# A change to a kernel

A Trainium2 kernel in Tile. Each change is traced through the code before it is run; then its result is given, and at the end why.

## The inputs

From the reference program:

~~~python
D_MODEL = 1024
BATCH = 1
SEQ = 512
DEPTH = 2
GLA_HEADS = 4
GLA_DK = D_MODEL // 2 // GLA_HEADS
GLA_DV = D_MODEL // GLA_HEADS
GLA_GATE_RANK = 16
GLA_TAU = 16.0
GLA_CHUNK = 64
NSA_HEADS = 16
NSA_GROUPS = 4
NSA_HPG = NSA_HEADS // NSA_GROUPS
NSA_HEAD_DIM = D_MODEL // NSA_HEADS
CMP_BLOCK = 32
CMP_STRIDE = 16
CMP_HIDDEN = 256
SLC_BLOCK = 64
SLC_TOP_N = 16
WINDOW = 512
Q_BLOCK = 128
ROPE_THETA = 500000.0
ROT_DIM = NSA_HEAD_DIM // 4
N_EXPERTS = 16
N_EXPERT_GROUPS = 4
EXPERTS_PER_GROUP = N_EXPERTS // N_EXPERT_GROUPS
TOP_K = 2
D_FF_EXPERT = D_MODEL // 4
DN_ALPHA = (2 * DEPTH) ** 0.25
DN_BETA = (8 * DEPTH) ** -0.25
LN_EPS = 1e-5
NEG = -1e30
BIG = 1e30
N_GLA_LAYERS = (DEPTH + 1) // 2
N_NSA_LAYERS = DEPTH // 2
GLA_IN = 2 * GLA_HEADS * GLA_DK + 2 * GLA_HEADS * GLA_DV + GLA_GATE_RANK
NSA_IN = NSA_HEADS * NSA_HEAD_DIM + 6 * NSA_GROUPS * NSA_HEAD_DIM + 3 * NSA_HEADS
kernel_name = 'hybrid_gla_nsa_moe_deepnorm'
_drawn_inputs = setup_inputs
def setup_inputs(seed: int = 0) -> dict:
    key = jax.random.key(seed)
    ks = jax.random.split(key, 20)
    f32 = jnp.float32
    def nrm(k, shape, scale):
        return jax.random.normal(k, shape, f32) * scale
    D = D_MODEL
    nG, nN = N_GLA_LAYERS, N_NSA_LAYERS
    cmp_in = CMP_BLOCK * NSA_HEAD_DIM
    return {
        'x': nrm(ks[0], (BATCH, SEQ, D), 1.0),
        'gla_w_in': nrm(ks[1], (nG, D, GLA_IN), D ** -0.5),
        'gla_w_gate_up': nrm(ks[2], (nG, GLA_GATE_RANK, GLA_HEADS * GLA_DK), GLA_GATE_RANK ** -0.5),
        'gla_b_gate': nrm(ks[3], (nG, GLA_HEADS * GLA_DK), 0.1),
        'gla_norm_g': 1.0 + nrm(ks[4], (nG, GLA_DV), 0.02),
        'gla_w_out': nrm(ks[5], (nG, GLA_HEADS * GLA_DV, D), DN_BETA * (GLA_HEADS * GLA_DV) ** -0.5),
        'nsa_w_in': nrm(ks[6], (nN, D, NSA_IN), D ** -0.5),
        'nsa_w_cmp_k1': nrm(ks[7], (nN, cmp_in, CMP_HIDDEN), cmp_in ** -0.5),
        'nsa_w_cmp_k2': nrm(ks[8], (nN, CMP_HIDDEN, NSA_HEAD_DIM), CMP_HIDDEN ** -0.5),
        'nsa_w_cmp_v1': nrm(ks[9], (nN, cmp_in, CMP_HIDDEN), cmp_in ** -0.5),
        'nsa_w_cmp_v2': nrm(ks[10], (nN, CMP_HIDDEN, NSA_HEAD_DIM), CMP_HIDDEN ** -0.5),
        'nsa_cmp_pe': nrm(ks[11], (nN, CMP_BLOCK, NSA_HEAD_DIM), 0.1),
        'nsa_w_out': nrm(ks[12], (nN, NSA_HEADS * NSA_HEAD_DIM, D), DN_BETA * (NSA_HEADS * NSA_HEAD_DIM) ** -0.5),
        'moe_w_router': nrm(ks[13], (D, N_EXPERTS), D ** -0.5),
        'moe_b_router': nrm(ks[14], (N_EXPERTS,), 0.01),
        'moe_w_gate': nrm(ks[15], (DEPTH, N_EXPERTS, D, D_FF_EXPERT), D ** -0.5),
        'moe_w_up': nrm(ks[16], (DEPTH, N_EXPERTS, D, D_FF_EXPERT), D ** -0.5),
        'moe_w_down': nrm(ks[17], (DEPTH, N_EXPERTS, D_FF_EXPERT, D), DN_BETA * D_FF_EXPERT ** -0.5),
        'ln_g': 1.0 + nrm(ks[18], (DEPTH, 2, D), 0.02),
        'ln_b': nrm(ks[19], (DEPTH, 2, D), 0.02),
    }
def setup_inputs(seed=0):
    import zlib
    import numpy as np
    out = dict(_drawn_inputs(seed))
    spreads = {}
    factors = {'gla_norm_g': 4.232, 'nsa_cmp_pe': 5.331}
    for name, (base, spread) in spreads.items():
        noise = np.random.default_rng([zlib.crc32(name.encode()), seed]).standard_normal(out[name].shape)
        drawn = base * np.exp(spread * noise) if base else spread * noise
        out[name] = __import__('jax').numpy.asarray(drawn.astype(out[name].dtype))
    for name, factor in factors.items():
        out[name] = (out[name] * factor).astype(out[name].dtype)
    return out
~~~

## The kernel

This version passes the check below. Parts that the changes do not touch are left out, as marked.

~~~python
import math
from contextlib import ExitStack, contextmanager
import concourse.bass as bass
import concourse.tile as tile
from concourse import mybir
from concourse._compat import with_exitstack
from concourse.masks import make_identity
F32 = mybir.dt.float32
F16 = mybir.dt.float16
BF16 = mybir.dt.bfloat16
I32 = mybir.dt.int32
U8 = mybir.dt.uint8
AF = mybir.ActivationFunctionType
OP = mybir.AluOpType
AX = mybir.AxisListType
P = 128
D = 1024
KT = 8
NT = 4
S = 512
WS = 64.0
IWS = 1.0 / WS
ALPHA = 4 ** 0.25
EPS = 1e-5
NE = 16
CAP = 96
SLOTS = NE * CAP
GTOP = 16.0
PUMP = 5
NSA_FIRST = (4, 6, 8, 0)
WCH = 2
NB = 12
NST = 3
NHL = dict(l=4, a=3)
RING = "aaallll"
HS = 16.0
NEG = -1e30
class Trunk:
    def __init__(self, ctx, tc, a, out):
        self.ctx, self.tc, self.nc, self.a, self.out = ctx, tc, tc.nc, a, out
        pool = lambda name, bufs, **kw: ctx.enter_context(tc.tile_pool(name=name, bufs=bufs, **kw))
        self.cst = pool("cst", 1)
        self.wp = pool("wp", 1)
        self.xp = pool("xp", 1)
        self.ps = pool("ps", 8, space=bass.MemoryType.PSUM)
        self.dr = pool("dr", 1, space=bass.MemoryType.DRAM)
        self.ph, self.big, self.na2 = None, None, 0
        self.hl, self.ring, self.unit = dict(l=self.wp), False, 0
        self.queue, self.lazy = [], []
        self.consts()
    @contextmanager
    def phase(self, name, na2=0):
        old = self.ph, self.big, self.na2
        with self.tc.tile_pool(name=name, bufs=1, reuse_waits="tile") as p:
            self.ph = p
            if na2:
                self.big, self.na2 = p, na2
            yield
        self.ph, self.big, self.na2 = old
    def later(self, *fns):
        self.queue.extend(fns)
    def pump(self, n=None):
        for _ in range(len(self.queue)):
            self.queue.pop(0)()
        n = len(self.lazy) if n is None else min(n, len(self.lazy))
        for _ in range(n):
            self.lazy.pop(0)()
    def drain(self):
        while self.queue or self.lazy:
            self.pump()
    def const(self, shape, dt, name):
        return self.cst.tile(shape, dt, name=name, tag=name)
    def bank(self, dt=F32):
        return self.ps.tile([P, 512] if dt == F32 else [P, 1024], dt, name="bank", tag="bank")
    def xtile(self, name):
        return self.xp.tile([P, D], F32, name=name, tag="x", bufs=5)
    def A2(self, name="A2"):
        return self.big.tile([P, D], F32, name=name, tag="A2", bufs=self.na2)
    def row(self, name):
        return self.xp.tile([P, D], F32, name=name, tag="T", bufs=5)
    def xt_tile(self, name="xt"):
        return self.xp.tile([P, 2, KT, P], F16, name=name, tag="T", bufs=5)
    def tmp(self, shape, dt, tag, bufs=2):
        return self.ph.tile(shape, dt, name=tag, tag=tag, bufs=bufs)
    def consts(self):
        nc, a = self.nc, self.a
        self.identf = self.const([P, P], F32, "identf")
        make_identity(nc, self.identf)
        self.ident = self.const([P, P], F16, "ident")
        nc.vector.tensor_copy(self.ident, self.identf)
        self.small = {}
    def load_small(self, group, pool):
        src = self.a["small_" + group]
        sm = pool.tile(list(src.shape), F32, name="small_" + group, tag="small_" + group)
        self.nc.sync.dma_start(sm, src)
        o = 0
        for name, n in SMALL[group]:
            self.small[name] = sm[:, o:o + n]
            o += n
    def bcast(self, name, row, n, pool=None, tag=None):
        t = (pool or self.cst).tile([P, n], F32, name=tag or name, tag=tag or name)
        self.nc.sync.dma_start(t, bass.AP(tensor=row.tensor, offset=row.offset, ap=[[0, P], [1, n]]))
        return t
    def ln_params(self, i):
        r = []
        for n in ("lng", "lnb"):
            row = self.a[n][i:i + 1]
            t = self.xp.tile([P, D], F32, name=n, tag="ln", bufs=2)
            self.nc.sync.dma_start(t, bass.AP(tensor=row.tensor, offset=row.offset, ap=[[0, P], [1, D]]))
            r.append(t)
        return r
    def fetch(self, src, slot=None, eng=None, spare=False):
        if slot is None:
            slot = RING[self.unit % len(RING)] if self.ring else "l"
            self.unit += 1
        if spare:
            st = self.wb.tile([P, 2048], F32, name="wsu", tag="wsu", bufs=NST)
        else:
            st = self.wp.tile([P, 2048], F32, name="wst", tag="wst", bufs=NST)
        (eng or self.nc.sync).dma_start(st, src)
        return st, slot
    def split(self, unit, after=()):
        nc = self.nc
        st, slot = unit
        hl = self.hl[slot].tile([P, 2, 2048], F16, name="wh" + slot, tag="wh" + slot, bufs=NHL[slot])
        with self.behind(*after):
            for c in range(WCH):
                s = slice(c * 2048 // WCH, (c + 1) * 2048 // WCH)
                nc.scalar.activation(hl[:, 0, s], st[:, s], AF.Copy, scale=WS)
                nc.vector.scalar_tensor_tensor(hl[:, 1, s], st[:, s], WS, hl[:, 0, s], op0=OP.mult, op1=OP.subtract)
        return hl[:, 0], hl[:, 1]
    def load_unit(self, src, after=(), slot=None, eng=None, spare=False):
        return self.split(self.fetch(src, slot, eng, spare), after)
    def load_expert(self, e, after=()):
        if e < NE:
            self.W[e] = [self.load_unit(self.a["moe"][self.layer, e, i], after, spare=e > 0 and e % 2 == 0) for i in range(3)]
    def moe_ahead(self, layer):
        self.layer, self.unit, self.ring, self.W = layer, 0, True, {}
        self.load_expert(0)
    @contextmanager
    def behind(self, *ins):
        with ExitStack() as order:
            for i in ins:
                if i is not None:
                    order.enter_context(self.tc.issue_after(i.ins))
            yield
    def split_small(self, src, n, name, pool):
        nc = self.nc
        scale = WS
        hl = pool.tile([P, 2, n], F16, name=name, tag=name)
        nc.scalar.activation(hl[:, 0], src, AF.Copy, scale=scale)
        nc.vector.scalar_tensor_tensor(hl[:, 1], src, scale, hl[:, 0], op0=OP.mult, op1=OP.subtract)
        return hl
    def hilo(self, hi, lo, src):
        self.nc.scalar.activation(hi, src, AF.Copy)
        self.nc.vector.tensor_sub(lo, src, hi)
    def mm3(self, out, terms, hi, lo):
        nc = self.nc
        n = len(terms)
        for i, (l, r) in enumerate(terms):
            nc.tensor.matmul(out, hi(l), hi(r), start=(i == 0), stop=False)
            nc.tensor.matmul(out, hi(l), lo(r), start=False, stop=False)
            nc.tensor.matmul(out, lo(l), hi(r), start=False, stop=(i == n - 1))
    def proj_stationary(self, w, c0, xT):
        nc = self.nc
        ps = self.bank()
        for k in range(KT):
            s = slice(k * 256 + c0, k * 256 + c0 + P)
            nc.tensor.matmul(ps, w[0][:, s], xT[0][:, k, :], start=(k == 0), stop=False)
            nc.tensor.matmul(ps, w[0][:, s], xT[1][:, k, :], start=False, stop=False)
            nc.tensor.matmul(ps, w[1][:, s], xT[0][:, k, :], start=False, stop=(k == KT - 1))
        return ps
    def proj_moving(self, out, w, xt):
        nc = self.nc
        for k in range(KT):
            s = slice(k * 256, (k + 1) * 256)
            nc.tensor.matmul(out, xt[0][:, k], w[0][:, s], start=(k == 0), stop=False)
            nc.tensor.matmul(out, xt[0][:, k], w[1][:, s], start=False, stop=False)
            nc.tensor.matmul(out, xt[1][:, k], w[0][:, s], start=False, stop=(k == KT - 1))
    def load_x(self):
        nc, a = self.nc, self.a
        xT = [self.ph.tile([P, KT, S], F16, name=f"xT{i}", tag="xT", bufs=2) for i in range(2)]
        for k in range(0, KT, 2):
            st = self.wp.tile([P, 2048], F32, name="wst", tag="wst", bufs=NST)
            v = st[:, :1024].rearrange("p (k t) -> p k t", k=2)
            nc.sync.dma_start(st[:, :1024], a["xT"][:, k * S:(k + 2) * S])
            self.hilo(xT[0][:, k:k + 2, :], xT[1][:, k:k + 2, :], v)
        return xT
    def load_x_rows(self):
        self.x = []
        for t in range(NT):
            self.x.append(self.xtile(f"x{t}"))
            self.nc.sync.dma_start(self.x[t], self.a["x"][t * P:(t + 1) * P, :])
    def transpose_split(self, src, name):
        nc = self.nc
        xt = self.xt_tile(name)
        for half in range(2):
            ps = self.bank()
            for j in range(4):
                k = half * 4 + j
                nc.tensor.transpose(ps[:, j * P:(j + 1) * P], src[:, k * P:(k + 1) * P], self.identf)
            v = ps.rearrange("p (k t) -> p k t", k=4)
            self.hilo(xt[:, 0, half * 4:half * 4 + 4], xt[:, 1, half * 4:half * 4 + 4], v)
        return [xt[:, 0], xt[:, 1]]
    def rsqrt(self, v, n, name):
        nc = self.nc
        t = self.tmp([P, 3, n], F32, "rsq" + name, 2)
        y, u = t[:, 0], t[:, 1]
        nc.vector.tensor_scalar(u.bitcast(I32), v.bitcast(I32), 1, None, op0=OP.logical_shift_right)
        nc.vector.tensor_scalar(y.bitcast(I32), u.bitcast(I32), -1.0, float(0x5F3759DF), op0=OP.mult, op1=OP.add)
        for _ in range(3):
            nc.vector.scalar_tensor_tensor(u, y, -0.5, y, op0=OP.mult, op1=OP.mult)
            nc.vector.tensor_mul(u, u, v)
            nc.vector.scalar_tensor_tensor(y, u, 1.5, y, op0=OP.add, op1=OP.mult)
        return y
    def ln_stats(self, r, half):
        if half == 0:
            self.bn = self.tmp([P, 2, 6], F32, "bn", 4)
        self.nc.vector.bn_stats(self.bn[:, half], r[:, half * 512:half * 512 + 512])
    def layer_norm(self, r, lng, lnb):
        nc = self.nc
        V = nc.vector
        st = self.tmp([P, 6], F32, "lnst", 4)
        mean, v, u, z = st[:, 0:1], st[:, 2:3], st[:, 3:4], st[:, 4:5]
        V.bn_aggr(st[:, 0:2], self.bn.rearrange("p a b -> p (a b)"))
        V.tensor_scalar(v, st[:, 1:2], 2.0 ** 26, EPS / (ALPHA * ALPHA) * 2.0 ** 26, op0=OP.mult, op1=OP.add)
        V.tensor_scalar(u.bitcast(I32), v.bitcast(I32), 1, None, op0=OP.logical_shift_right)
        V.tensor_scalar(z.bitcast(I32), u.bitcast(I32), -1.0, float(0x5F3759DF) - 2.0 ** 31, op0=OP.mult, op1=OP.add)
# ... lines 229 to 232 left out
    def ln_final(self, r, lng, lnb, mean, z, b=None):
        nc = self.nc
        V = nc.vector
# ... lines 236 to 246 left out
    def ln_pair(self, r):
        nc = self.nc
        V = nc.vector
        st = self.tmp([P, 6, 2], F32, "lnst2", 2)
        v, u, z, b = (st[:, i] for i in range(2, 6))
        mv = st[:, 0:2].rearrange("p a b -> p (a b)")
        for i in range(2):
            for half in range(2):
# ... lines 255 to 265 left out
    def moe_norm(self, t):
        for half in range(2):
            self.ln_stats(self.x[t], half)
        return self.layer_norm(self.x[t], *self.moe_ln)
    def out_proj_begin(self, w, lng, lnb):
        self.op = w, lng, lnb
        self.oT, self.xT = [None] * NT, [None] * NT
        self.rs = self.xp.tile([P, NT, NE], F32, name="rs", tag="rs", bufs=2)
    def out_proj(self, t, half):
        nc = self.nc
        w, lng, lnb = self.op
        if half == 0:
            self.r = self.xtile(f"r{t}")
        r = self.r
        ps = self.bank()
        for u in range(2):
            self.proj_moving(ps[:, u * 256:(u + 1) * 256], w[half * 2 + u], self.oT[t])
        hs = slice(half * 512, half * 512 + 512)
        nc.vector.scalar_tensor_tensor(r[:, hs], ps, IWS / ALPHA, self.x[t][:, hs], op0=OP.mult, op1=OP.add)
        self.ln_stats(r, half)
        if half == 1:
            self.layer_norm(r, lng, lnb)
            self.x[t] = r
            self.later(lambda: self.finish(t))
    def finish(self, t):
        nc = self.nc
        xt = self.xT[t] = self.transpose_split(self.x[t], f"xt{t}")
        o = self.bank()[:, :NE]
        for k in range(KT):
            s = slice(k * NE, (k + 1) * NE)
            nc.tensor.matmul(o, xt[0][:, k], self.wr[:, 0, s], start=(k == 0), stop=False)
            nc.tensor.matmul(o, xt[0][:, k], self.wr[:, 1, s], start=False, stop=False)
            nc.tensor.matmul(o, xt[1][:, k], self.wr[:, 0, s], start=False, stop=(k == KT - 1))
        self.scored = nc.scalar.activation(self.rs[:, t], o, AF.Tanh, scale=0.5 * IWS)
    def gla(self, xT):
        nc, a = self.nc, self.a
        sm = self.small
        W = a["gla_in"]
# ... lines 304 to 325 left out
        B = lambda name: self.big.tile([P, S], F32, name=name, tag="B", bufs=NB)
        c64 = lambda t: t.rearrange("p (c i) -> p c i", i=64)
        pair = lambda t: t.rearrange("p (a b i) -> p a b i", b=2, i=64)
        E, Z = [], []
        for h in range(4):
            z = self.bank()
            nc.tensor.matmul(z, wgu[:, h * P:(h + 1) * P], gl, start=True, stop=True)
            a2 = self.A2("gate")
            E.append((a2[:, :S], a2[:, S:]))
            Z.append(z)
        def gates():
# ... lines 337 to 346 left out
            for h in range(4):
# ... lines 348 to 350 left out
                d = self.big.tile([P, 16], F32, name=f"dec{h}", tag=f"dec{h}")
# ... lines 352 to 355 left out
        def evac(h, pq, pk):
# ... lines 357 to 373 left out
            def scores():
                s1, s2 = self.bank(), self.bank()
                for p in range(4):
                    ps_ = slice(p * P, (p + 1) * P)
                    nc.tensor.matmul(s1[:, ps_], kk[:, ps_], q[:, ps_], start=True, stop=True)
                for p in range(4):
                    ps_ = slice(p * P, (p + 1) * P)
                    nc.tensor.matmul(s2[:64, ps_], ken[:, p * P:p * P + 64], q[:, ps_],
                                     start=True, stop=True)
                nc.vector.copy_predicated(t.rearrange("p (a i) -> p a i", a=4), msk_b,
                                          s1.rearrange("p (a i) -> p a i", a=4))
# ... lines 385 to 393 left out
        for h in range(4):
            if h % 2 == 0:
                wq[0] = self.load_unit(W[h // 2])
                wq[1] = self.load_unit(W[2 + h // 2])
            pq = self.proj_stationary(wq[0], (h % 2) * P, xT)
            pk = self.proj_stationary(wq[1], (h % 2) * P, xT)
# ... lines 400 to 402 left out
            evac(h, pq, pk)
        wv = [self.load_unit(W[4 + u]) for u in range(2)]
        v = [self.A2("v") for _ in range(NT)]
        gr = [None] * NT
        def vunit(u, tp):
            ps = self.bank()
            for j in range(2):
                self.proj_moving(ps[:, j * 256:(j + 1) * 256], wv[u], xv[tp * 2 + j])
            for j in range(2):
                nc.scalar.activation(v[tp * 2 + j][:, u * 256:(u + 1) * 256],
                                     ps[:, j * 256:(j + 1) * 256], AF.Copy, scale=IWS)
        def runit(u, tp):
            ps = self.bank()
            for j in range(2):
                self.proj_moving(ps[:, j * 256:(j + 1) * 256], wv[4 + u], xv[tp * 2 + j])
            for j in range(2):
                if gr[tp * 2 + j] is None:
                    gr[tp * 2 + j] = self.A2("gr")
                g = gr[tp * 2 + j][:, u * 256:(u + 1) * 256]
                nc.scalar.activation(g, ps[:, j * 256:(j + 1) * 256], AF.Silu, scale=IWS)
                nc.gpsimd.tensor_mul(g, g, ng)
        for u in range(8):
            if u + 2 < 8:
                wv.append(self.load_unit(W[6 + u]))
            for tp in range(2):
                (vunit if u < 4 else runit)(u % 4, tp)
                self.pump()
        return q2, k2T, dec, PT, v, gr
    def gla_out(self, q2, k2T, dec, PT, v, gr):
        nc = self.nc
        st = [None] * 4
        def heads(p):
            sl = slice(p * P, (p + 1) * P)
            og = self.row("og")
            ss = self.tmp([P, 4], F32, "ss", 2)
            pos = []
            for h in range(4):
                hs = slice(h * 256, (h + 1) * 256)
                if h % 2 == 0:
                    pb = self.bank()
                    kb = self.bank() if p < 3 else None
                cs = slice(h % 2 * 256, h % 2 * 256 + 256)
                po = pb[:, cs]
                nc.tensor.matmul(po, PT[h][:, sl], v[p][:, hs], start=True, stop=(p == 0))
                if p:
                    nc.tensor.matmul(po, q2[h][:, sl], st[h], start=False, stop=True)
                if p < 3:
                    pk = kb[:, cs]
                    nc.tensor.matmul(pk, k2T[h][:, sl], v[p][:, hs], start=True, stop=True)
                    ns = self.tmp([P, 256], F32, f"st{h}", 2)
                    if p:
                        nc.vector.scalar_tensor_tensor(ns, st[h], dec[h][:, 8 + p:9 + p], pk, op0=OP.mult, op1=OP.add)
                    else:
                        nc.scalar.copy(ns, pk)
                    st[h] = ns
                jk = self.tmp([P, 256], F16, "jk", 2)
                nc.scalar.activation(jk, po, AF.Square, accum_out=ss[:, h:h + 1])
                pos.append(po)
            nc.vector.tensor_scalar(ss, ss, 1.0 / 256, EPS, op0=OP.mult, op1=OP.add)
            y = self.rsqrt(ss, 4, "g")
            for h in range(4):
                hs = slice(h * 256, (h + 1) * 256)
                nc.vector.scalar_tensor_tensor(og[:, hs], pos[h], y[:, h:h + 1], gr[p][:, hs],
                                               op0=OP.mult, op1=OP.mult)
            return og
        for p in range(4):
            og = heads(p)
            self.pump()
            if p:
                self.out_proj(p - 1, 0)
                self.out_proj(p - 1, 1)
            self.oT[p] = self.transpose_split(og, f"oT{p}")
        self.moe_ahead(0)
        self.out_proj(3, 0)
        self.pump()
        self.out_proj(3, 1)
        self.drain()
    def moe_consts(self):
        nc = self.nc
        ws = self.small["wr"]
        self.wr = self.split_small(ws, KT * NE, "wrs", self.cst)
        br = self.bcast("br", self.a["br"], NE)
        self.brh = br
        g = self.const([P, 4], F32, "iog")
        nc.gpsimd.iota(g, pattern=[[-1, 4]], base=4, channel_multiplier=0, allow_small_or_imprecise_dtypes=True)
        self.grank = g
        b = self.const([P, NE], F32, "ebase")
        nc.gpsimd.iota(b, pattern=[[CAP, NE]], base=0, channel_multiplier=0, allow_small_or_imprecise_dtypes=True)
        self.ebase = b
        self.ones = self.const([P, P], F16, "ones")
        nc.vector.memset(self.ones, 1.0)
        jp = self.const([P, P], F32, "jp")
        nc.gpsimd.iota(jp, pattern=[[1, P]], base=0, channel_multiplier=-1, allow_small_or_imprecise_dtypes=True)
        self.before = self.const([P, P], F16, "before")
        nc.vector.tensor_scalar(self.before, jp, 0.0, None, op0=OP.is_gt)
        self.yslots = self.dr.tile([SLOTS, D], F32, name="yslots")
        self.lower = self.const([P, 4, 4], F32, "lower")
        nc.gpsimd.iota(self.lower, pattern=[[1, 4], [-1, 4]], base=0, channel_multiplier=0,
                       allow_small_or_imprecise_dtypes=True)
        nc.vector.tensor_scalar(self.lower, self.lower, 0.0, None, op0=OP.is_gt)
        self.icap = self.const([P, CAP], F32, "icap")
        nc.gpsimd.iota(self.icap, pattern=[[1, CAP]], base=0, channel_multiplier=0,
                       allow_small_or_imprecise_dtypes=True)
    def route(self):
        nc = self.nc
        T = lambda shape, name, dt=F32: self.tmp(shape, dt, "rt_" + name, 1)
        V = nc.vector
# ... lines 510 to 552 left out
        for u in range(NT):
            nc.tensor.matmul(pc, self.ones, o16[:, u], start=(u == 0), stop=(u == NT - 1))
        pos = pp[:, :NT * NE].rearrange("p (t e) -> p t e", t=NT)
        px = self.tmp([P, NT, NE], F32, "rt_px", 2)
        self.routed = V.tensor_add(px, pos, far)
        for c in range(2):
            V.scalar_tensor_tensor(e4(oh[:, c]), cnt, float(c), ingb, op0=OP.is_equal, op1=OP.mult)
# ... lines 560 to 562 left out
        o2 = oh.rearrange("p c t e -> p c (t e)")
        V.tensor_mul(pr, o2, ov.rearrange("p t e -> p (t e)")[:, None, :].to_broadcast([P, 2, NT * NE]))
        sl = self.tmp([P, 2 * NT], F32, "rt_sl", 1)
        V.tensor_reduce(sl, pr.rearrange("p c (t e) -> p (c t) e", e=NE), axis=AX.X, op=OP.add)
        gi = self.tmp([P, 2 * NT], I32, "rt_gi", 2)
        V.tensor_scalar(gi, sl, float(SLOTS - 1), None, op0=OP.min)
        cm = self.tmp([P, 1], F32, "rt_cm", 1)
        V.tensor_reduce(cm, pc, axis=AX.X, op=OP.max)
        ci = self.tmp([P, 1], I32, "rt_ci", 2)
        V.tensor_copy(ci, cm)
        V.tensor_mul(pr, o2, s.rearrange("p t e -> p (t e)")[:, None, :].to_broadcast([P, 2, NT * NE]))
        gw = self.tmp([P, 2, NT], F32, "rt_gw", 2)
        V.tensor_reduce(gw.rearrange("p c t -> p (c t)"), pr.rearrange("p c (t e) -> p (c t) e", e=NE),
                        axis=AX.X, op=OP.add)
        sm = T([P, NT], "sm")
        V.tensor_add(sm, gw[:, 0], gw[:, 1])
        V.reciprocal(sm, sm)
        V.tensor_mul(gw, gw, sm[:, None, :].to_broadcast([P, 2, NT]))
        V.tensor_scalar(gw, gw, 1.0 / ALPHA, None, op0=OP.mult)
        gm = self.tmp([P, NT, NE], F32, "rt_gm", 2)
        V.tensor_mul(gm, oh[:, 0], gw[:, 0][:, :, None].to_broadcast([P, NT, NE]))
        g2 = T([P, NT, NE], "g2")
        V.tensor_mul(g2, oh[:, 1], gw[:, 1][:, :, None].to_broadcast([P, NT, NE]))
        V.tensor_add(gm, gm, g2)
        fit = T([P, 1], "fit")
        V.tensor_scalar(fit, cm, float(CAP), None, op0=OP.is_le)
        gs = T([P, NT, NE], "gs")
        V.tensor_scalar(gs, gm, fit, None, op0=OP.mult)
        gh = self.tmp([P, NT, NE, 2], F16, "rt_gh", 1)
        V.tensor_copy(gh[..., 0], gs)
        V.tensor_sub(gh[..., 1], gs, gh[..., 0])
        return px, gi, gh, gm, ci
    def moe(self, layer, xT, ahead=()):
        nc, a = self.nc, self.a
        px, gi, gh, gm, ci = self.route()
        xs = []
        for t in range(NT):
            v = self.tmp([P, 2, D], F16, "xs", NT)
            nc.scalar.activation(v[:, 0], self.x[t], AF.Copy)
            nc.gpsimd.tensor_sub(v[:, 1], self.x[t], v[:, 0])
            xs.append(v)
        W, XH, load = self.W, {}, self.load_expert
        def dispatch(e):
            if e >= NE:
                return
            oh = self.tmp([P, NT, CAP], F16, "ohe", 3)
            for t in range(NT):
                (nc.gpsimd if e else nc.vector).tensor_scalar(oh[:, t], self.icap, px[:, t, e:e + 1], None, op0=OP.is_equal)
            xh = self.tmp([P, 2, KT, CAP], F16, "xh", 2)
            for half in range(2):
                ps = self.bank()
                for j in range(4):
                    k = half * 4 + j
                    o = ps[:, j * CAP:(j + 1) * CAP]
                    for t in range(NT):
                        for i in range(2):
                            nc.tensor.matmul(o, xs[t][:, i, k * P:(k + 1) * P], oh[:, t], start=(t == 0 and i == 0),
                                             stop=(t == NT - 1 and i == 1))
                v = ps[:, :4 * CAP].rearrange("p (k c) -> p k c", k=4)
                self.hilo(xh[:, 0, half * 4:half * 4 + 4], xh[:, 1, half * 4:half * 4 + 4], v)
            o = ps[:CAP, 4 * CAP:4 * CAP + 2]
            for t in range(NT):
                nc.tensor.matmul(o, oh[:, t], gh[:, t, e], start=(t == 0), stop=(t == NT - 1))
            g = self.tmp([P, 3], F32, "gslot", 2)
            nc.scalar.activation(g[:CAP, 1:3], o, AF.Copy, scale=IWS / HS, accum_out=g[:CAP, 0:1])
            XH[e] = xh, g[:CAP, 0:1]
        dispatch(0)
        load(1, (self.routed, self.scored))
        load(2, (self.routed, self.scored))
        first = []
        for e in range(NE):
            wg, wu, wd = W.pop(e)
            xh, gs = XH.pop(e)
            hp = self.bank()
            for i, w in enumerate((wg, wu)):
                for fb in range(2):
                    o = hp[:, (2 * i + fb) * CAP:(2 * i + fb + 1) * CAP]
                    for k in range(KT):
                        s = slice(k * 256 + fb * P, k * 256 + fb * P + P)
                        nc.tensor.matmul(o, w[0][:, s], xh[:, 0, k], start=(k == 0), stop=False)
                        nc.tensor.matmul(o, w[1][:, s], xh[:, 0, k], start=False, stop=False)
                        nc.tensor.matmul(o, w[0][:, s], xh[:, 1, k], start=False, stop=(k == KT - 1))
            sg = self.tmp([P, 2 * CAP], F32, "sg", 2)
            nc.scalar.activation(sg, hp[:, :2 * CAP], AF.Silu, scale=IWS)
            h = self.tmp([P, 2 * CAP], F32, "h", 2)
            nc.vector.scalar_tensor_tensor(h, hp[:, 2 * CAP:4 * CAP], HS * IWS, sg, op0=OP.mult, op1=OP.mult)
            hh = self.tmp([P, 2, 2, CAP], F16, "hh", 2)
            h3 = h.rearrange("p (f c) -> p f c", f=2)
            self.hilo(hh[:, 0], hh[:, 1], h3)
            dispatch(e + 1)
            load(e + 3)
            if e == NE - 2:
                first = [self.load_unit(src, slot="l") for src in ahead[:1]]
                ahead = [self.fetch(src, "l") for src in ahead[1:]]
                self.ring = False
            y = self.A2("y")
            for n in range(2):
                py = self.bank()
                for fb in range(2):
                    s = slice(fb * D + n * 512, fb * D + n * 512 + 512)
                    nc.tensor.matmul(py[:CAP], hh[:, 0, fb], wd[0][:, s], start=(fb == 0), stop=False)
                    nc.tensor.matmul(py[:CAP], hh[:, 0, fb], wd[1][:, s], start=False, stop=False)
                    nc.tensor.matmul(py[:CAP], hh[:, 1, fb], wd[0][:, s], start=False, stop=(fb == 1))
                last = nc.scalar.activation(y[:CAP, n * 512:(n + 1) * 512], py[:CAP], AF.Copy, scale=gs)
            nc.scalar.dma_start(self.yslots[e * CAP:(e + 1) * CAP, :], y[:CAP])
        for c, t in ((0, 0), (0, 1), (1, 0), (0, 2), (1, 1), (0, 3), (1, 2), (1, 3)):
            j = c * NT + t
            nc.gpsimd.indirect_dma_start(
                out=self.x[t], out_offset=None, in_=self.yslots[:],
                in_offset=bass.IndirectOffsetOnAxis(ap=gi[:, j:j + 1], axis=0), compute_op=OP.add)
        first += [self.split(u, (last,)) for u in ahead]
        self.dense_moe(layer, xT, gm, ci)
        return first
    def dense_moe(self, layer, xT, gm, ci):
        nc, tc, a = self.nc, self.tc, self.a
        load = nc.values_load(ci[0:1, 0:1], min_val=0, max_val=2 * S)
        with tc.If(load > CAP):
            nc.vector.tensor_scalar(gm, gm, IWS / HS, None, op0=OP.mult)
            with tc.For_i(0, NE, 1) as e:
                wg, wu, wd = (self.load_unit(a["moe"][layer, bass.ds(e, 1), i].rearrange("o p f -> (o p) f"), slot="a")
                              for i in range(3))
                hh = self.A2("dhh").bitcast(F16).rearrange("p (i f s) -> p i f s", i=2, f=2)
                for fb in range(2):
                    ps = []
                    for w in (wg, wu):
# ... lines 688 to 711 left out
    def nsa_consts(self):
        nc = self.nc
        T = lambda shape, name, dt=BF16: self.tmp(shape, dt, name, 1)
# ... lines 715 to 743 left out
    def k_layout(self, kt, kf):
        nc = self.nc
        nc.scalar.copy(kt[..., 0:64], kf)
        nc.vector.tensor_copy(kt[..., 64:128], kt[..., 0:64])
        nc.vector.tensor_sub(kt[..., 128:192], kf, kt[..., 0:64])
    def nsa(self, first):
# ... lines 750 to 752 left out
        T = lambda shape, name, dt=F16, bufs=1: self.tmp(shape, dt, name, bufs)
        PT = lambda shape, name, dt=F16: base.tile(shape, dt, name=name, tag=name, bufs=1)
# ... lines 755 to 757 left out
        self.hl["a"] = self.ctx.enter_context(self.tc.tile_pool(name="wa1", bufs=1, side="right", reuse_waits="tile"))
        with self.phase("nsaa"):
            self.out_proj_begin([self.load_unit(a["nsa_out"][u]) for u in range(4)], *self.ln_params(2))
            self.nsa_attn(T, *n)
        return self.xT
    def nsa_proj(self, first, T, PT):
        nc, a = self.nc, self.a
        sm = self.small
        W = a["nsa_in"]
# ... lines 767 to 773 left out
        V = [[PT([P, 4, 129], f"V{b}{t}") for t in range(NT)] for b in range(2)]
# ... lines 775 to 777 left out
        PE = lambda shape, name, dt=F16: self.ph.tile(shape, dt, name=name, tag="pe", bufs=4)
        pl = {}
        flat = lambda v: v.rearrange("p j h d -> p (j h d)")
        def gates():
            gb = self.bank()
            for t in range(NT):
                o = gb[:, t * 48:(t + 1) * 48]
                for k in range(KT):
                    s = slice(k * 48, (k + 1) * 48)
                    nc.tensor.matmul(o, xt[t][0][:, k], ngw[:, 0, s], start=(k == 0), stop=False)
                    nc.tensor.matmul(o, xt[t][0][:, k], ngw[:, 1, s], start=False, stop=False)
                    nc.tensor.matmul(o, xt[t][1][:, k], ngw[:, 0, s], start=False, stop=(k == KT - 1))
            g1 = gate.rearrange("p t h b -> p (t h b)")
            nc.scalar.activation(g1, gb[:, :NT * 48], AF.Tanh, scale=0.5 * IWS)
            nc.vector.tensor_scalar(g1, g1, 0.5, 0.5, op0=OP.mult, op1=OP.add)
# ... lines 793 to 840 left out
        def compress2(kind):
            h, w2 = hm[kind]
            po = self.bank()[:, :64]
            for b in range(2):
                ws = slice(b * 64, (b + 1) * 64)
                nc.tensor.matmul(po, h[:, b, 0], w2[:, 0, ws], start=(b == 0), stop=False)
                nc.tensor.matmul(po, h[:, b, 0], w2[:, 1, ws], start=False, stop=False)
                nc.tensor.matmul(po, h[:, b, 1], w2[:, 0, ws], start=False, stop=(b == 1))
            of = T([P, 64], "of", F32, 2)
            nc.vector.tensor_scalar(of, po, 0.5 * IWS, None, op0=OP.mult)
            if kind == "v":
                nc.scalar.copy(vc[:, 0:64], of)
# ... lines 853 to 860 left out
            def post():
                pt = self.bank(F16)
                nc.tensor.transpose(pt[:, 0:128], kt[:, 0:128], self.ident)
                nc.tensor.transpose(pt[:70, 128:256], kt[:, 128:198], self.ident)
                nc.scalar.copy(kcA, pt[:, 0:128])
                nc.scalar.copy(kcB[:70], pt[:70, 128:256])
                for g in range(2):
                    maxima(g)
# ... lines 869 to 879 left out
                def post(i, n):
                    pt = self.bank(F16)
                    for jh in range(8):
                        nc.tensor.transpose(pt[:n, jh * P:(jh + 1) * P], kt[:, jh, i * 128:i * 128 + n], self.ident)
                    dst = (kA, kB)[i][b][:n, :, tp * 256:(tp + 1) * 256].rearrange("p g (j k) -> p g j k", j=2)
                    src = pt[:n].rearrange("p (j g k) -> p g j k", j=2, g=4)
                    if i == 0:
                        nc.scalar.copy(dst, src)
                    else:
                        nc.vector.tensor_copy(dst, src)
                self.later(lambda: post(0, 128), lambda: post(1, 70))
            return evac
        def evac_v(b):
            def evac(tp, ps):
                for j in range(2):
                    v = V[b][tp * 2 + j]
                    nc.scalar.activation(v[:, :, 0:64], ps[:, j], AF.Copy, scale=IWS)
                    nc.vector.scalar_tensor_tensor(v[:, :, 65:129], ps[:, j], IWS, v[:, :, 0:64],
                                                   op0=OP.mult, op1=OP.subtract)
                    nc.gpsimd.memset(v[:, :, 64:65], 1.0)
            return evac
        QT = {}
        def evac_q(g):
            def evac(tp, ps):
# ... lines 904 to 912 left out
                def post():
                    pt = self.bank(F16)
                    for j in range(2):
                        for h in range(4):
                            nc.tensor.transpose(pt[:, (j * 4 + h) * P:(j * 4 + h + 1) * P],
                                                QT[g][:, tp * 2 + j, h, 0:128], self.ident)
                    nc.scalar.copy(flat(qA[g][:, tp * 2:tp * 2 + 2]), pt)
                self.later(post)
                if tp == 1 and g > 1:
                    maxima(g)
            return evac
        def maxima(g):
            mm = T([P, 3, NT, 4], "mm", F32, 2)
            def cmp():
                mc = self.bank()
                nc.tensor.matmul(mc.rearrange("p (t h c) -> p t h c", t=NT, h=4), self.identb, self.cmq[:, :, None, :].to_broadcast([P, NT, 4, 32]), start=True, stop=False,
                                 skip_group_check=True)
                for t in range(NT):
                    for h in range(4):
                        c = (t * 4 + h) * 32
                        nc.tensor.matmul(mc[:, c:c + 32], qA[g][:, t, h], kcA[:, g * 32:(g + 1) * 32], start=False,
                                         stop=(t == 3 and h == 3), skip_group_check=True)
                m = mm[:, 2].rearrange("p t h -> p (t h)")
                nc.vector.tensor_reduce(m, mc.rearrange("p (a c) -> p a c", c=32), axis=AX.X, op=OP.max)
                nc.vector.tensor_scalar(m, m, -30000.0, None, op0=OP.max)
            def part(t, b, h1):
                n = (t + 1) * P
                hb = (4, 2, 1, 1)[t]
                for h0 in range(h1, h1 + (4, 4, 2, 2)[t], hb):
                    sc = self.bank()
                    for i in range(hb):
                        o = sc[:, i * n:(i + 1) * n]
                        nc.tensor.matmul(o, qA[g][:, t, h0 + i], kA[b][:, g, :n], start=True, stop=False)
                        nc.tensor.matmul(o[:, n - P:], self.identb, self.mq, start=False, stop=True)
                    nc.vector.tensor_reduce(mm[:, b, t, h0:h0 + hb], sc[:, :hb * n].rearrange("p (h n) -> p h n", h=hb),
                                            axis=AX.X, op=OP.max)
            def fin():
                mt = QT[g][:, :, :, 128:134].rearrange("p t h (b e) -> p b t h e", b=3)
                nc.vector.tensor_scalar(mt[:, :, :, :, 0], mm, -1.0, None, op0=OP.mult)
                nc.vector.scalar_tensor_tensor(mt[:, :, :, :, 1], mm, -1.0, mt[:, :, :, :, 0], op0=OP.mult,
                                               op1=OP.subtract)
            def post(tp):
                pt = self.bank(F16)
                for j in range(2):
                    for h in range(4):
                        c = (j * 4 + h) * P
                        nc.tensor.transpose(pt[:70, c:c + P], QT[g][:, tp * 2 + j, h, 64:134], self.ident)
                nc.scalar.copy(qB[g][:70, tp * 2:tp * 2 + 2].rearrange("p t q -> p (t q)"), pt[:70])
# ... lines 961 to 968 left out
        def project(kind, arg, w, tp):
            ps = self.bank()
            for j in range(2):
                self.proj_moving(ps[:, j * 256:(j + 1) * 256], w, xt[tp * 2 + j])
            self.pump(PUMP)
            evacs[kind](arg)(tp, ps.rearrange("p (j h d) -> p j h d", j=2, d=64))
        ws = first
        xt, last = [None] * NT, None
        def norm(t, last):
            with self.behind(last):
                last = self.moe_norm(t)
            xt[t] = self.transpose_split(self.x[t], f"xt{t}")
            return last
# ... lines 982 to 993 left out
        run = [("q", 1), ("ck", 0), ("ck", 1), ("q", 2), ("q", 3), ("c", "v"), ("v", 0), ("v", 1), ("cv", 0), ("cv", 1)]
        ws = [self.load_unit(srcs[i], eng=nc.gpsimd) for i in range(2)]
        gates()
        for i, r in enumerate(run):
            if i + 2 < len(srcs):
                ws.append(self.load_unit(srcs[i + 2], eng=None if i else nc.gpsimd))
            if r[0] in ("ck", "cv"):
                compress(r[0][1], r[1], ws[i])
# ... lines 1002 to 1006 left out
    def nsa_attn(self, T, kcA, kcB, vc, kA, kB, V, qA, qB, gate):
# ... lines 1008 to 1010 left out
        qb = lambda g, t: qB[g][:70, t]
        def split(hi, lo, src, diag):
            i = cnt[0]
            cnt[0] += 1
            if i % 2:
                nc.scalar.activation(hi, src, AF.Copy)
            else:
                nc.vector.tensor_copy(hi, src)
            (nc.gpsimd if not diag and i % 3 == 0 else nc.vector).tensor_sub(lo, src, hi)
        def cmp_scores(t):
            cs = self.bank()
            nc.tensor.matmul(cs.rearrange("p (h q) -> p h q", h=4), self.identb,
                             self.cmt[:, t][:, None, :].to_broadcast([P, 4, P]), start=True, stop=False,
                             skip_group_check=True)
            for g in range(4):
                gs = slice(g * 32, (g + 1) * 32)
                nc.tensor.matmul(cs[gs], kcA[:, gs], qa(g, t), start=False, stop=False, skip_group_check=True,
                                 tile_position=(0, g * 32))
                nc.tensor.matmul(cs[gs], kcB[:70, gs], qb(g, t), start=False, stop=(g == 3), skip_group_check=True,
                                 tile_position=(0, g * 32))
            pc = T([P, S], "pf", F32, 3)
            nc.scalar.activation(pc, cs, AF.Exp)
            pch = T([P, 2, S], "pch", F16, 2)
            split(pch[:, 0], pch[:, 1], pc, True)
            return pch
        def scores(t, g, b):
            ph = self.wp.tile([P, 4, 2, S], F16, name="ph", tag="wst", bufs=NST)
            for j in range(t, -1, -1):
                st = self.bank()
                js = slice(j * P, (j + 1) * P)
                nc.tensor.matmul(st, kA[b][:, g, js], qa(g, t), start=True, stop=False)
                nc.tensor.matmul(st, kB[b][:70, g, js], qb(g, t), start=False, stop=True)
                pf = T([P, S], "pf", F32, 3)
                nc.scalar.activation(pf, st, AF.Exp)
                if j == t:
                    v = pf.rearrange("p (h q) -> p h q", h=4)
                    nc.gpsimd.affine_select(v, v, pattern=[[0, 4], [1, P]], compare_op=OP.is_ge, fill=0.0,
                                            base=0, channel_multiplier=-1)
                split(ph[:, j, 0], ph[:, j, 1], pf, j == t)
            return ph
        def pv(t, g, b, ph):
            ob = self.bank()
            for h in range(4):
                hs = slice(h * P, (h + 1) * P)
                o0 = ob[:, h * 65:(h + 1) * 65]
                for j in range(t + 1):
                    nc.tensor.matmul(o0, ph[:, j, 0, hs], V[b][j][:, g, 0:65], start=(j == 0), stop=False)
                    nc.tensor.matmul(o0[:, :64], ph[:, j, 0, hs], V[b][j][:, g, 65:129], start=False, stop=False)
                    nc.tensor.matmul(o0, ph[:, j, 1, hs], V[b][j][:, g, 0:65], start=False, stop=(j == t))
            return ob
        def cmp_pv(g, pch):
            gs = slice(g * 32, (g + 1) * 32)
            ob = self.bank()
            for h in range(4):
                hs = slice(h * P, (h + 1) * P)
                o0 = ob[:, h * 65:(h + 1) * 65]
                nc.tensor.matmul(o0, pch[gs, 0, hs], vc[gs, 0:65], start=True, stop=False, tile_position=(g * 32, 0))
                nc.tensor.matmul(o0[:, :64], pch[gs, 0, hs], vc[gs, 65:129], start=False, stop=False,
                                 tile_position=(g * 32, 0))
                nc.tensor.matmul(o0, pch[gs, 1, hs], vc[gs, 0:65], start=False, stop=True, tile_position=(g * 32, 0))
            return ob
        def combine(t, g, i, ob, o):
# ... lines 1073 to 1075 left out
            nc.vector.tensor_mul(cf, cf, gate[:, t, g * 4:(g + 1) * 4, i])
            og = o[:, g * 256:(g + 1) * 256].rearrange("p (h d) -> p h d", h=4)
            v = ob[:, :260].rearrange("p (h d) -> p h d", h=4)[:, :, 0:64]
            cb = cf[:, :, None].to_broadcast([P, 4, 64])
            if i == 0:
                nc.vector.tensor_mul(og, v, cb)
            else:
                tt = T([P, 4, 64], "ott", F32, 2)
                nc.vector.tensor_mul(tt, v, cb)
                nc.gpsimd.tensor_add(og, og, tt)
        order = [(t, g, b) for t in (3, 2, 1, 0) for g in range(4) for b in range(2)]
        pch, o, ph = {}, {}, {}
        def begin(i):
            if i < len(order):
                t, g, b = order[i]
                if g == 0 and b == 0:
                    pch[t] = cmp_scores(t)
                    o[t] = self.row("o")
                ph[i] = scores(t, g, b)
        fill = []
        begin(0)
        for i, (t, g, b) in enumerate(order):
            begin(i + 1)
            if b == 0:
                combine(t, g, 0, cmp_pv(g, pch[t]), o[t])
            combine(t, g, 1 + b, pv(t, g, b, ph.pop(i)), o[t])
            self.pump()
            if fill and i % 2:
                fill.pop(0)()
            if i == len(order) - 5:
                self.moe_ahead(1)
            if g == 3 and b == 1:
                def tr(t=t):
                    self.oT[t] = self.transpose_split(o[t], f"oT{t}")
                fill += [tr, lambda t=t: self.out_proj(t, 0), lambda t=t: self.out_proj(t, 1)]
        for f in fill:
            f()
            self.pump()
        self.drain()
SMALL = {
    "gla": [("gl", 128), ("gbg", 4)],
    "base": [("wr", 128), ("pe", 16), ("rc", 32), ("rs", 32), ("cc", 8), ("cs", 8)],
    "nsa": [("ng", 384), ("w2k", 128), ("w2v", 128)],
}
@with_exitstack
def trunk_kernel(ctx: ExitStack, tc: tile.TileContext, a, out, stage=99):
    nc = tc.nc
    m = Trunk(ctx, tc, a, out)
    for layer in range(2):
        if layer == 0:
            with m.phase("gla", 8):
                with m.phase("glap"):
                    m.load_small("gla", m.ph)
                    xT = m.load_x()
                    m.load_small("base", m.cst)
                    m.moe_consts()
                    g = m.gla(xT)
                m.load_x_rows()
                wa = tc.tile_pool(name="wa0", bufs=1, side="right", reuse_waits="tile")
                m.hl["a"] = wa.__enter__()
                with m.phase("glao"):
                    m.out_proj_begin([m.load_unit(a["gla_out"][u]) for u in range(4)], *m.ln_params(0))
                    m.gla_out(*g)
        else:
            if stage < 2:
                break
            with m.phase("nsa"):
                m.nsa(first)
        if stage >= 2 * layer + 1:
            with tc.tile_pool(name=f"wb{layer}", bufs=1, reuse_waits="tile") as m.wb, m.phase(f"moe{layer}", 3):
                m.moe_ln = m.ln_params(2 * layer + 1)
                first = m.moe(layer, m.xT, () if layer else [a["nsa_in"][u] for u in NSA_FIRST])
        if layer == 0:
            wa.__exit__(None, None, None)
    m.ph = m.cst
    def store(t):
        for h in range(2):
            nc.sync.dma_start(out[t * P:(t + 1) * P, h * 512:h * 512 + 512], m.x[t][:, h * 512:h * 512 + 512])
# ... lines 1154 to 1158 left out
    for t in (0, 2):
        with m.behind(last):
            last, st = m.ln_pair(m.x[t:t + 2])
        m.ln_final(m.x[t], *m.moe_ln, *st[0])
        m.ln_final(m.x[t + 1], *m.moe_ln, *(st[1] if t == 0 else st[1][:2]))
        store(t)
        store(t + 1)
def layout(inputs):
    import numpy as np
    f = {k: np.ascontiguousarray(np.asarray(v)) for k, v in inputs.items()}
    def units(w):
        n = w.shape[1] // 256
        return np.ascontiguousarray(w.reshape(KT, P, n, 256).transpose(2, 1, 0, 3).reshape(n, P, 2048))
    def rows(w):
        return np.ascontiguousarray(w.reshape(-1, P, w.shape[1]).transpose(1, 0, 2).reshape(P, -1))
# ... lines 1174 to 1177 left out
    inv = np.power(np.float32(500000.0), -np.arange(half, dtype=np.float32) * np.float32(2.0 / 16)).astype(np.float32)
    pos = np.arange(S, dtype=np.float32)
    ang = pos[:, None] * inv[None, :]
    ce = np.tile(np.append(np.arange(31) * 16 + 31, 0), 4).astype(np.float32)
    cang = ce[:, None] * inv[None, :]
# ... lines 1183 to 1196 left out
    arrays = {
# ... lines 1198 to 1200 left out
        "lng": f["ln_g"].reshape(4, D), "lnb": f["ln_b"].reshape(4, D),
        "br": f["moe_b_router"].reshape(1, NE), "moe": np.stack([gu(wg), gu(wu), dn], axis=2),
        "nsa_in": units(nw[:, :2560]), "nsa_out": units(f["nsa_w_out"][0]),
        "ck1": c1(f["nsa_w_cmp_k1"][0]), "cv1": c1(f["nsa_w_cmp_v1"][0]),
    }
    return {k: np.ascontiguousarray(v) for k, v in arrays.items()}
def kernel(**inputs):
    import concourse.bacc as _bacc
    from concourse.bass_utils import run_bass_kernel_spmd as _run
    nc = _bacc.Bacc("TRN2", target_bir_lowering=False, num_devices=1)
    arrays = layout(inputs)
    aps = {n: nc.dram_tensor(n, v.shape, mybir.dt.from_np(v.dtype), kind="ExternalInput").ap() for n, v in arrays.items()}
    out = nc.dram_tensor("out", (S, D), F32, kind="ExternalOutput").ap()
    with tile.TileContext(nc) as tc:
        trunk_kernel(tc, aps, out)
    r = _run(nc, [arrays], core_ids=[0])
    return r.results[0]["out"].reshape(1, S, D)
~~~

## The check

Each version is built for the chip and then run in the instruction-level simulator with its race detector on. The run must end, and the outputs must be finite and agree with the reference within bounds. A version can fail by a data race, a semaphore race, a deadlock, NaN or inf, wrong values, a read of memory that it has not written, or a refusal by the build. The simulator fills memory that was never written with NaN and refuses most reads of bytes that still belong to an earlier tile. Tile gives a tile its slot at its first write; tiles of one tag take their slots in the order in which the code first writes them, while other ready work may be reordered; a deadlock over slots is found when the kernel is built.

## Change 1, to the kernel above

~~~diff
--- before.py
+++ after.py
@@ -131,12 +131,17 @@
         return hl[:, 0], hl[:, 1]
     def load_unit(self, src, after=(), slot=None, eng=None, spare=False):
         return self.split(self.fetch(src, slot, eng, spare), after)
-    def load_expert(self, e, after=()):
+    def fetch_expert(self, e):
         if e < NE:
-            self.W[e] = [self.load_unit(self.a["moe"][self.layer, e, i], after, spare=e > 0 and e % 2 == 0) for i in range(3)]
-    def moe_ahead(self, layer):
-        self.layer, self.unit, self.ring, self.W = layer, 0, True, {}
-        self.load_expert(0)
+            self.st[e] = [self.fetch(self.a["moe"][self.layer, e, i], spare=e > 0 and e % 2 == 0) for i in range(3)]
+    def split_expert(self, e, after=()):
+        if e < NE:
+            self.W[e] = [self.split(u, after) for u in self.st.pop(e)]
+    def moe_ahead(self, layer, after=()):
+        self.layer, self.unit, self.ring, self.W, self.st = layer, 0, True, {}, {}
+        self.fetch_expert(0)
+        self.split_expert(0, after)
+        self.fetch_expert(1)
     @contextmanager
     def behind(self, *ins):
         with ExitStack() as order:
@@ -456,14 +461,16 @@
                         nc.scalar.copy(ns, pk)
                     st[h] = ns
                 jk = self.tmp([P, 256], F16, "jk", 2)
-                nc.scalar.activation(jk, po, AF.Square, accum_out=ss[:, h:h + 1])
+                sq = nc.scalar.activation(jk, po, AF.Square, accum_out=ss[:, h:h + 1])
                 pos.append(po)
             nc.vector.tensor_scalar(ss, ss, 1.0 / 256, EPS, op0=OP.mult, op1=OP.add)
             y = self.rsqrt(ss, 4, "g")
             for h in range(4):
                 hs = slice(h * 256, (h + 1) * 256)
-                nc.vector.scalar_tensor_tensor(og[:, hs], pos[h], y[:, h:h + 1], gr[p][:, hs],
-                                               op0=OP.mult, op1=OP.mult)
+                og_ins = nc.vector.scalar_tensor_tensor(og[:, hs], pos[h], y[:, h:h + 1], gr[p][:, hs],
+                                                        op0=OP.mult, op1=OP.mult)
+            if p == 2:
+                self.mark = og_ins, sq
             return og
         for p in range(4):
             og = heads(p)
@@ -472,7 +479,7 @@
                 self.out_proj(p - 1, 0)
                 self.out_proj(p - 1, 1)
             self.oT[p] = self.transpose_split(og, f"oT{p}")
-        self.moe_ahead(0)
+        self.moe_ahead(0, self.mark)
         self.out_proj(3, 0)
         self.pump()
         self.out_proj(3, 1)
@@ -594,6 +601,7 @@
         return px, gi, gh, gm, ci
     def moe(self, layer, xT, ahead=()):
         nc, a = self.nc, self.a
+        self.fetch_expert(2)
         px, gi, gh, gm, ci = self.route()
         xs = []
         for t in range(NT):
@@ -601,7 +609,7 @@
             nc.scalar.activation(v[:, 0], self.x[t], AF.Copy)
             nc.gpsimd.tensor_sub(v[:, 1], self.x[t], v[:, 0])
             xs.append(v)
-        W, XH, load = self.W, {}, self.load_expert
+        W, XH = self.W, {}
         def dispatch(e):
             if e >= NE:
                 return
@@ -627,8 +635,7 @@
             nc.scalar.activation(g[:CAP, 1:3], o, AF.Copy, scale=IWS / HS, accum_out=g[:CAP, 0:1])
             XH[e] = xh, g[:CAP, 0:1]
         dispatch(0)
-        load(1, (self.routed, self.scored))
-        load(2, (self.routed, self.scored))
+        self.split_expert(1, (self.routed, self.scored))
         first = []
         for e in range(NE):
             wg, wu, wd = W.pop(e)
@@ -650,7 +657,8 @@
             h3 = h.rearrange("p (f c) -> p f c", f=2)
             self.hilo(hh[:, 0], hh[:, 1], h3)
             dispatch(e + 1)
-            load(e + 3)
+            self.split_expert(e + 2)
+            self.fetch_expert(e + 3)
             if e == NE - 2:
                 first = [self.load_unit(src, slot="l") for src in ahead[:1]]
                 ahead = [self.fetch(src, "l") for src in ahead[1:]]
~~~

### Trace

1. Hunks in the diff's order.
 - `load_expert` splits into `fetch_expert` (DMA into tag "wst", or "wsu" when `spare`) and `split_expert` (reads the staging tiles, writes tags "whl"/"wha"). `moe_ahead` gains `after`, a dict `self.st`, and a fetch of expert 1 behind expert 0.
 - `heads` keeps two instruction handles, and at `p == 2` stores `self.mark`.
 - `gla_out` calls `self.moe_ahead(0, self.mark)`.
 - `moe` begins with `self.fetch_expert(2)`; the local `load` goes away.
 - The two `load` calls before the loop become `self.split_expert(1, (self.routed, self.scored))`.
 - In the loop, `load(e + 3)` becomes `split_expert(e + 2)` then `fetch_expert(e + 3)`.

2. Names. `self.st` is set in `moe_ahead`, which runs before each `moe` (in `gla_out` for layer 0, at `i == len(order) - 5` in `nsa_attn` for layer 1). `self.mark` is a tuple of two returned instructions; `behind` takes `i.ins` from each, as it already does for `self.scored`, another activation's return. `p == 2` runs before the call after the loop. `self.wb` is bound by `as m.wb` before `m.moe`, so `fetch_expert(2)`, the first spare fetch, finds its pool. Names are sound.

3. Does the ring still hand out the same slot letters? `fetch` draws `RING[self.unit % 7]`, and fetches still run 0, 1, 2, and so on. Expert 0 gets units 0-2: a, a, a. Expert 1 gets 3-5: l, l, l. Expert 2 gets 6-8: l, a, a. Splits also run in that order. With 3 + 4 = 7 slots, unit n reuses the slot of unit n - 7: expert e + 2's last unit 3e + 8 displaces 3e + 1, which is `wu` of expert e. In trip e the split comes after the gate and up matmuls, so that reader stands earlier in the code. In trip 0, unit 8 displaces unit 1, already read; in trip 7, unit 29 displaces unit 22, likewise. Last: trip 13 splits expert 15, and trips 14 and 15 fall out at `if e < NE`. The wh ring closes.

4. Staging in the MoE loop: experts 1, 3, 5 use "wst" and 2, 4, 6 use "wsu", three slots each. Before the loop, split 1 frees "wst"; trip 0 splits 2 (frees "wsu") and fetches 3 into "wst"; trip 1 splits 3 and fetches 4 into "wsu". Trip 12 splits 14 and fetches 15 into "wst"; trip 13 splits 15; trip 14's `ahead` fetches then find "wst" free, one being split at once and the other three filling three slots. No tile there waits on a later one.

5. Layer 0, the prefetch point. `moe_ahead(0, self.mark)` fetches expert 0 into "wst", splits it into the three "wha" slots of `wa0`, then fetches expert 1 into "wst". After it, `gla_out` runs `out_proj(3, 0)`, `pump`, `out_proj(3, 1)` and `drain`. The printed bodies of `out_proj`, `finish` and `transpose_split` allocate "x", "T", "rs" and bank tiles, none from "wst". `layer_norm` is partly left out (lines 229 to 232). Expert 1 may therefore sit in "wst" until `split_expert(1, ...)`, whose "whl" slots come free once the `gla_out` weights have been read by `out_proj(3, 1)`. The new order edges to `mark` point at heads(2), which needs nothing from expert 0. Layer 0 makes progress.

6. Layer 1, the prefetch point. Here `moe_ahead(1)` is called in the middle of the attention loop, and another user of the same tag exists: in `scores`,
`ph = self.wp.tile([P, 4, 2, S], F16, name="ph", tag="wst", bufs=NST)`.
`self.wp` is the pool of `fetch`'s "wst", and `NST = 3`. Question: are any `ph` tiles first written after the expert 1 fetch and needed before expert 1 is split?

7. Run by hand. `order` has 4 x 4 x 2 = 32 entries; i = 24 to 31 are t = 0. The call is at i = 27. Each trip begins with `begin(i + 1)`, so by then `ph` 0 to 28 have been written in code order. Trip 27 has popped ph[27] and used it in `pv`; ph[28] still awaits `pv` in trip 28. After the call, trip 28 calls `begin(29)`, trip 29 `begin(30)`, trip 30 `begin(31)`: three more `ph` tiles of tag "wst".

8. First-write order of "wst" around the call: ph27, ph28, expert 0 units 0, 1, 2, expert 1 units 3, 4, 5, then ph29, ph30, ph31. Expert 0 takes the slots as ph26, ph27 and ph28 are consumed; `pv` of 28 needs only ph28 and V, so that proceeds. Splits of units 0-2 go to "wha" in pool `wa1`; the four `nsa_out` units went to "l" because `moe` set `self.ring = False` earlier and `fetch` then returns "l". The "wha" slots are thus open, the splits run, and the three "wst" slots free.

9. Units 3, 4, 5 then take all three slots. ph29 requires one back. A slot is released by the readers of its tile, and the only readers of `self.st[1]` are the splits in
`self.W[e] = [self.split(u, after) for u in self.st.pop(e)]`
called for e = 1 only in `moe`, as `self.split_expert(1, (self.routed, self.scored))`.

10. Can those splits run early? Two obstacles.
 - Order: `behind` puts them after `self.routed` and `self.scored` on their engines. `scored` is the Tanh of the last `finish`, reading `self.x[t]` after `out_proj`; `finish` of t = 0 needs `oT[0]`, the transpose of `o[0]`, whose columns 512 to 1023 come from i = 28 to 31, hence from ph29 to ph31.
 - Space: units 3-5 have letter "l", whose four slots hold the `nsa_out` weights. Those are last read by `out_proj(0, 0)` and `out_proj(0, 1)`, which also need `oT[0]`.

11. The loop is closed: ph29 waits for a "wst" slot; that slot waits for the split of expert 1; the split waits for `out_proj` of t = 0; that waits for `o[0]`, which waits for `pv` on ph29. Could reordering write ph29 before unit 3? Tiles of one tag get first writes in code order, so no. In the old code only expert 0 was fetched at this point, and its split went to free "wha" slots, which let ph29 through. Lines left out of `nsa_attn` (1008 to 1010 and 1073 to 1075) and `nsa` do not carry the tag bookkeeping above.

12. Remaining places: `dense_moe` calls `load_unit`, whose body is unchanged. The new operands are the same DMA, Copy and `scalar_tensor_tensor` forms as before. No shape or dtype changed, and pool sizes stay the same.

13. Weighing: one fault is found, certain on every schedule because it follows from slot count, first-write order and the dependences of steps 10 and 11. It lies in layer 1 at trip 28 and would be met while slots are assigned at build, before any value is computed. The version is expected to fail by deadlock over the "wst" slots.

Verdict before the run: it deadlocks (chance of passing: 3 in 100).

### Result

The version deadlocked.

~~~text
DeadlockException: Deadlock detected!
Tile lng_12309 (needed by I-12310, InstDMACopy from kernel.py::109) is waiting for a slot of tag 'ln' of pool 'xp' (bufs=2); all of that tag's slots are held by lnb_9379, lng_9377.
Tile ph_11876 (needed by I-11883, InstActivation from kernel.py::1024) is waiting for a slot of tag 'wst' of pool 'wp' (bufs=3); all of that tag's slots are held by wst_11870, wst_11872, wst_11874.
If the tiles on a line above must be live at the same time, raise bufs= for their tag or give some of them another tag.
  line 1222, in kernel: with tile.TileContext(nc) as tc:
~~~

## Trying a fix

Steps 9 to 11 found this: ph_11876 is ph29, and wst_11870, wst_11872, wst_11874 are expert 1's units, filling bufs=3. The 'ln' line follows from it. A repair must put layer 1's fetch after ph31 but keep layer 0's; the end of the attention loop does so.

~~~diff
--- before.py
+++ after.py
@@ -142,5 +142,4 @@
         self.fetch_expert(0)
         self.split_expert(0, after)
-        self.fetch_expert(1)
     @contextmanager
     def behind(self, *ins):
@@ -481,4 +480,5 @@
             self.oT[p] = self.transpose_split(og, f"oT{p}")
         self.moe_ahead(0, self.mark)
+        self.fetch_expert(1)
         self.out_proj(3, 0)
         self.pump()
@@ -1117,4 +1117,5 @@
                     self.oT[t] = self.transpose_split(o[t], f"oT{t}")
                 fill += [tr, lambda t=t: self.out_proj(t, 0), lambda t=t: self.out_proj(t, 1)]
+        self.fetch_expert(1)
         for f in fill:
             f()
~~~

Now ph29 to ph31 are written ahead of expert 1's units, and their readers in pv need nothing from those units. The remaining fill calls write no "wst" tile, so the units may wait for their split. The ring still draws units 3 to 5, and no pool grows. The risk left is a second fault in the MoE loop that the build never reached; slot counts there close, so a pass is likely. Chance of passing: 90 in 100.

The patched version passed the check.

The run confirms that both layers build and agree with the reference; the patched version was not run on a chip. The patch cures the fault. Layer 1's fetch of expert 1 now comes behind the first writes of ph29 to ph31, yet still ahead of the remaining `fill` calls and of `moe`. The try's words 'A repair must put' are too strong: staging tiles of their own tag for expert 1 would also let ph29 through, if they fit. Its words 'the MoE loop that the build never reached' hold for layer 1 only: the "wst" tiles of layer 0's loop stand earlier in the code than the three that held the slots, so they had been given slots before the build stopped. That the `fill` calls write no "wst" tile is likely for the left-out lines of `layer_norm`. No run tested the edits singly, and no other printed place needs mending.

## Why change 1 failed

The rule, stated under "The check", is that tiles of one tag are first written in code order, so a waiting `ph` cannot pass tiles fetched ahead of it, even if those depend on it for their release. Before the change, `moe_ahead` fetched only expert 0, whose split into free "wha" slots gave "wst" back; expert 1 was loaded in `moe`, behind the last `ph`.

On a chip. The build stops while the instructions are being ordered, so no program exists and nothing reaches a chip.

The trace in hindsight. The forecast before the run was right, by the real cause. Steps 7 to 11 decided it, and they hold. One step is false in a detail. Step 5 says the printed bodies of `out_proj`, `finish` and `transpose_split` 'allocate "x", "T", "rs" and bank tiles'; "rs" is allocated in `out_proj_begin`, while `out_proj` also reaches "bn" through `ln_stats`. None of these is "wst", so its conclusion stands. Step 5 also rested on the partly omitted `layer_norm`; the patched version, which keeps expert 1's fetch before `out_proj(3, 0)`, settles that the build finds no deadlock there. The MoE-loop staging of step 4 is supported by the same pass.

To carry over. When a prefetch is moved ahead of its consumer, list every later first write of the same tag, in each caller, and, where the prefetched tiles leave too few slots for those, check that the prefetched tiles' readers do not depend on the later tiles, be it through data, order edges or slots of another tag.
